# SwiGLU stage: SBUF overlay of down-projection buffers on the activation-form storage, earlier residual loads, and a reordered schedule for the input sums and splits

A Trainium2 kernel in raw Bass, reviewed for correctness before it was run.

## The reference

~~~python
import jax, jax.numpy as jnp
from jax import lax
import numpy as np
D_MODEL = 1024
BATCH = 1
SEQ = 2048
DEPTH = 1
DEC_BATCH = 1
DEC_SEQ = 512
PAST_LEN = 128
N_META = 16
EPS = 1e-6
CONV_WIDTH = 3 * D_MODEL // 8
CONV_HEADS = 6
POOL_GROUPS = 4
POOL_WINDOWS = (2, 4, 8, 16)
POOL_WIDTH = 3 * D_MODEL // 8
POOL_GROUP_DIM = POOL_WIDTH // POOL_GROUPS
FOURIER_HEADS = 4
FOURIER_WIDTH = D_MODEL - CONV_WIDTH - POOL_WIDTH
FOURIER_HEAD_DIM = FOURIER_WIDTH // FOURIER_HEADS
MIX_WIDTH = CONV_WIDTH + POOL_WIDTH + FOURIER_WIDTH
IN_WIDTH = 3 * CONV_WIDTH + POOL_WIDTH + FOURIER_WIDTH
D_FF = -(-8 * D_MODEL // (3 * 256)) * 256
kernel_name = "hymba_conv_pool_fourier_encoder"
def _rms(x):
    xf = x.astype(jnp.float32)
    return xf * lax.rsqrt(jnp.mean(xf * xf, axis=-1, keepdims=True) + EPS)
def _rmsnorm(x, g):
    return (_rms(x) * g.astype(jnp.float32)).astype(x.dtype)
def _short_conv(u, w):
    up = jnp.pad(u, ((0, 0), (1, 1), (0, 0)))
    return up[:, :-2] * w[0] + up[:, 1:-1] * w[1] + up[:, 2:] * w[2]
def _centred_mean_minus_self(u, window):
    L = u.shape[1]
    left = window // 2
    right = window - 1 - left
    uf = u.astype(jnp.float32)
    cs = jnp.pad(jnp.cumsum(uf, axis=1), ((0, 0), (1, 0), (0, 0)))
    csp = jnp.pad(cs, ((0, 0), (left, right), (0, 0)), mode="edge")
    hi = csp[:, left + right + 1:left + right + 1 + L]
    lo = csp[:, :L]
    pos = jnp.arange(L)
    cnt = (jnp.minimum(pos + right, L - 1) - jnp.maximum(pos - left, 0) + 1).astype(jnp.float32)
    return ((hi - lo) / cnt[None, :, None] - uf).astype(u.dtype)
def _multiscale_pool(u, pool_w, pool_scale):
    outs = []
    for gi, win in enumerate(POOL_WINDOWS):
        ug = u[..., gi * POOL_GROUP_DIM:(gi + 1) * POOL_GROUP_DIM]
        outs.append(_centred_mean_minus_self(ug, win) @ pool_w[gi])
    return jnp.concatenate(outs, axis=-1) * pool_scale
def _fourier(u):
    B_, L, _ = u.shape
    uh = u.astype(jnp.float32).reshape(B_, L, FOURIER_HEADS, FOURIER_HEAD_DIM).transpose(0, 2, 1, 3)
    f = jnp.fft.fft2(uh, axes=(-2, -1), norm="ortho").real
    return f.transpose(0, 2, 1, 3).reshape(B_, L, FOURIER_WIDTH).astype(u.dtype)
def _layer(h, norm1_g, w_in, conv_w, pool_w, pool_scale, mix_g, w_out, norm2_g, w_gate_up, w_down):
    u = _rmsnorm(h, norm1_g)
    z = u @ w_in
    c0 = CONV_WIDTH
    xa, gb, gc = z[..., :c0], z[..., c0:2 * c0], z[..., 2 * c0:3 * c0]
    xp = z[..., 3 * c0:3 * c0 + POOL_WIDTH]
    xf = z[..., 3 * c0 + POOL_WIDTH:]
    a = gb * _short_conv(gc * xa, conv_w)
    p = _multiscale_pool(xp, pool_w, pool_scale)
    f = _fourier(xf)
    mix = jnp.concatenate([_rms(a), _rms(p), _rms(f)], axis=-1) * mix_g.astype(jnp.float32)
    h = h + mix.astype(h.dtype) @ w_out
    v = _rmsnorm(h, norm2_g)
    gu = v @ w_gate_up
    gate, up = gu[..., :D_FF], gu[..., D_FF:]
    return h + (jax.nn.silu(gate) * up) @ w_down
def _trunk(x, meta_tokens, norm1_g, w_in, conv_w, pool_w, pool_scale, mix_g, w_out, norm2_g, w_gate_up, w_down, final_g):
    B_ = x.shape[0]
    meta = jnp.broadcast_to(meta_tokens.astype(x.dtype)[None], (B_, N_META, D_MODEL))
    h = jnp.concatenate([meta, x], axis=1)
    for l in range(DEPTH):
        h = _layer(h, norm1_g[l], w_in[l], conv_w[l], pool_w[l], pool_scale[l], mix_g[l],
                   w_out[l], norm2_g[l], w_gate_up[l], w_down[l])
    return _rmsnorm(h, final_g)[:, N_META:]
def setup_inputs(seed: int = 0) -> dict:
    key = jax.random.key(seed)
    ks = jax.random.split(key, 16)
    f32 = jnp.float32
    nrm = lambda k, shape, s: jax.random.normal(k, shape, f32) * s
    return {
        "x_prompt": nrm(ks[0], (BATCH, SEQ, D_MODEL), 1.0),
        "x_sample": nrm(ks[1], (DEC_BATCH, DEC_SEQ, D_MODEL), 1.0),
        "meta_tokens": nrm(ks[2], (N_META, D_MODEL), 1.0),
        "norm1_g": 1.0 + nrm(ks[3], (DEPTH, D_MODEL), 0.02),
        "w_in": nrm(ks[4], (DEPTH, D_MODEL, IN_WIDTH), D_MODEL ** -0.5),
        "conv_w": nrm(ks[5], (DEPTH, 3, CONV_WIDTH), 3 ** -0.5),
        "pool_w": nrm(ks[6], (DEPTH, POOL_GROUPS, POOL_GROUP_DIM, POOL_GROUP_DIM), POOL_GROUP_DIM ** -0.5),
        "pool_scale": 1.0 + nrm(ks[7], (DEPTH, POOL_WIDTH), 0.1),
        "mix_g": 1.0 + nrm(ks[8], (DEPTH, MIX_WIDTH), 0.02),
        "w_out": nrm(ks[9], (DEPTH, MIX_WIDTH, D_MODEL), MIX_WIDTH ** -0.5),
        "norm2_g": 1.0 + nrm(ks[10], (DEPTH, D_MODEL), 0.02),
        "w_gate_up": nrm(ks[11], (DEPTH, D_MODEL, 2 * D_FF), D_MODEL ** -0.5),
        "w_down": nrm(ks[12], (DEPTH, D_FF, D_MODEL), D_FF ** -0.5),
        "final_g": 1.0 + nrm(ks[13], (D_MODEL,), 0.02),
    }
def reference(x_prompt, x_sample, meta_tokens, norm1_g, w_in, conv_w, pool_w, pool_scale, mix_g,
              w_out, norm2_g, w_gate_up, w_down, final_g):
    y_prompt = _trunk(x_prompt, meta_tokens, norm1_g, w_in, conv_w, pool_w, pool_scale, mix_g,
                      w_out, norm2_g, w_gate_up, w_down, final_g)
    y_sample = _trunk(x_sample, meta_tokens, norm1_g, w_in, conv_w, pool_w, pool_scale, mix_g,
                      w_out, norm2_g, w_gate_up, w_down, final_g)
    return (y_prompt, y_sample)
_drawn_inputs = setup_inputs
def setup_inputs(seed=0):
    import zlib
    import numpy as np
    out = dict(_drawn_inputs(seed))
    spreads = {}
    factors = {'norm1_g': 2.941, 'mix_g': 3.879, 'norm2_g': 5.215, 'final_g': 2.739}
    for name, (base, spread) in spreads.items():
        noise = np.random.default_rng([zlib.crc32(name.encode()), seed]).standard_normal(out[name].shape)
        drawn = base * np.exp(spread * noise) if base else spread * noise
        out[name] = __import__('jax').numpy.asarray(drawn.astype(out[name].dtype))
    for name, factor in factors.items():
        out[name] = (out[name] * factor).astype(out[name].dtype)
    return out
~~~

## The kernel before

This version passed the check below.

Parts that the change does not touch are left out, as marked.

~~~python
from contextlib import ExitStack
import numpy as np
import concourse.bass as bass
from concourse import mybir
from concourse.alu_op_type import AluOpType as ALU
ACT = mybir.ActivationFunctionType
F32 = mybir.dt.float32
F32R = mybir.dt.float32r
P = 128
D = 1024
KD = D // P
META = 16
SEQ, DEC = 2048, 512
L1, L2 = META + SEQ, META + DEC
T = 512
NT = T // P
NB1 = SEQ // T
NBLK = (SEQ + DEC) // T
CONV = 3 * D // 8
HALO = 8
GROUP = CONV // 4
FOUR = D - 2 * CONV
HD = FOUR // 4
DFF = -(-8 * D // (3 * 256)) * 256
MF = DFF // P
EPS = 1e-6
NPAN = 3 * CONV // P
KCH, NCH = 344, 3
K2 = L2 // 2
WINDOWS = (2, 4, 8, 16)
RING = 4
START = (0, 1, 2, 3)
PANELS = NBLK * KD
HF = MF // 2
FORMS = 7
UNIT = D // 2
HALVES = (428, 428, 424)
SEQ_AT = (0, 428, 856)
TOKEN_AT = (1704, 848, 0)
HSEQ = sum(HALVES)
GU_ITER = HF * len(HALVES)
GU_UNITS = 2 * FORMS * GU_ITER
UNIT_RING = 8
PAIRS = ((0, 4), (4, 3), (7, 3))
GROUP_OF = (0, 0, 0, 1, 1, 1, 2, 2)
FIRST, LAST = (0, 3, 6), (2, 5, 7)
assert NCH * KCH == L1 // 2 and DFF % 256 == 0 and KD % RING == 0 and HSEQ == (SEQ + DEC) // 2
def split_product(pe, out, w, x, first, last):
    pe.matmul(out, w[0], x[0], start=first, stop=False, skip_group_check=True)
    pe.matmul(out, w[0], x[1], start=False, stop=False, skip_group_check=True)
# ... lines 51 to 58 left out
class Forms:
    T1, T3, T2, T4 = range(4)
    B11, B12, B21, B22 = range(4)
    def __init__(self, nc, ctx, name, quadrants, sums, pieces):
        self.made = [ctx.enter_context(nc.semaphore(f"{name}_{s}_waves_made")) for s in ("even", "odd")]
# ... lines 64 to 101 left out
def project(nc, c, gu, ident, half, eps, tail, tail_stored):
    W = META + T
    with ExitStack() as ctx:
        sb = lambda n, s, d=F32: ctx.enter_context(nc.sbuf_tensor(n + "_sb", s, d))
        sem = lambda n: ctx.enter_context(nc.semaphore(n))
# ... lines 107 to 129 left out
        bank = ctx.enter_context(nc.psum_tensor("proj_bank", [P, 8, 512], F32))
        flat = lambda a: a.rearrange("p t n -> p (t n)")
        raw = [flat(a[:, :, :])[:, 0:D] for a in (gated, outer, zp)]
        RAW = len(raw)
# ... lines 134 to 154 left out
        PLAIN = [j for j in range(NPAN)] + [NPAN + 3, NPAN + 4]
        META_GROUPS = [(0, 4), (4, 4), (8, 4), (NPAN + 3, 2)]
        XA, GC, GB, ZP = range(4)
        ORDER = [q for t in range(3) for q in (t, 6 + t, 3 + t, NPAN + t)]
        READ = {XA: 1, GB: 2, ZP: 3}
# ... lines 160 to 176 left out
        def _(sp):
# ... lines 178 to 184 left out
            def load(r, t):
                row = T * r + P * t
                sp.dma_start(xt[:, t, :], c["x"][bass.ds(row, P), :]).then_inc(landed[t], 16)
            sp.dma_start(pw, c["pool_w"].rearrange("g j o -> j g o")).then_inc(wp_landed, 16)
            for g in range(4):
# ... lines 190 to 203 left out
            for row in (0, L1):
                sp.dma_start(c["xf"][row:row + META, :], xf_st[0:META, 1, :]).then_inc(xf_stored[1], 16)
            def body(r, more):
                if more:
# ... lines 208 to 216 left out
                for t in range(NT):
                    sp.wait_ge(xf_read, tile(r, t) + 2)
                    row = T * r - T + META + P * t if more else L1 + META + P * t
                    sp.dma_start(c["xf"][bass.ds(row, P), :], xf_st[:, t % 2, :]).then_inc(xf_stored[t % 2], 16)
            def flush(q):
                sp.wait_ge(tail_made, q + 1)
# ... lines 223 to 249 left out
        def _(act):
# ... lines 251 to 262 left out
            def u_tile(r, t):
                u_split(tile(r, t), lambda h: u_hi[:, 4 * h:4 * h + 4, P * t:P * t + P])
            def w_split(n):
                act.wait_ge(raw_landed[n % RAW], 16 * (n // RAW + 1))
                act.activation(w_hi[:, PLAIN[n], :, :], panel_view(raw[n % RAW]), ACT.Copy).then_inc(w_hi_done, 1)
# ... lines 268 to 336 left out
        def _(dve):
            dve.wait_ge(consts, 16 * 7)
            STEPS = 3 * 3 + 3 * 8
            CONV_TAIL_STEPS = 2 + 3 * 4
            TAIL_STEPS = CONV_TAIL_STEPS + 1 + 4 + 4 + 1 + 3 + 3
# ... lines 342 to 350 left out
            def u_tile(r, t):
                part = lambda u: lambda h: u[:, 4 * h:4 * h + 4, P * t:P * t + P]
                u_split(tile(r, t), part(u_hi), part(u_lo))
            def w_split(n):
                dve.wait_ge(w_hi_done, n + 1)
                dve.tensor_tensor(w_lo[:, PLAIN[n], :, :], panel_view(raw[n % RAW]),
# ... lines 357 to 558 left out
class Feed:
    def __init__(self, nc, ctx, c):
        sb = lambda n, s, d=F32: ctx.enter_context(nc.sbuf_tensor(n + "_sb", s, d))
        sem = lambda n: ctx.enter_context(nc.semaphore(n))
# ... lines 563 to 618 left out
def fourier(nc, c, feed, tail_stored):
    EXTRA = L1 // 2 % P + 1
    TILES1, TILES2 = L1 // 2 // P + 1, L2 // 2 // P + 1
    TILES, PIECE = TILES1 + TILES2, 3
    assert L2 // 2 % P + 1 == EXTRA and TILES2 == PIECE and TILES1 % PIECE == 0
    SLOTS = 3
    CH = KCH
    with ExitStack() as ctx:
        sb = lambda n, s, d=F32: ctx.enter_context(nc.sbuf_tensor(n + "_sb", s, d))
        sem = lambda n: ctx.enter_context(nc.semaphore(n))
# ... lines 629 to 642 left out
        bank = ctx.enter_context(nc.psum_tensor("dft_bank", [P, 8, 512], F32))
# ... lines 644 to 649 left out
        PIECES = TILES // PIECE
# ... lines 651 to 692 left out
        HEAD = 3
        is_last = lambda ch: isinstance(ch, int) and ch == NCH
        STARTERS = [("panel", q) for q in START] + [("mix", k) for k in range(KD)]
# ... lines 696 to 934 left out
def outproj(nc, c, feed, ident, half, eps):
    BANKS = (4, 5, 6, 7, 0, 1, 2, 3)
    FIRST_TURN = (*range(1, 8), 0)
    SQUARES = 13
    with ExitStack() as ctx:
        sb = lambda n, s, d=F32: ctx.enter_context(nc.sbuf_tensor(n + "_sb", s, d))
        sem = lambda n: ctx.enter_context(nc.semaphore(n))
# ... lines 942 to 950 left out
        bank = ctx.enter_context(nc.psum_tensor("out_bank", [P, 8, 512], F32))
# ... lines 952 to 968 left out
        def _(sp):
            def h_load(b, t):
                if b >= 2:
                    sp.wait_ge(h_stored, 16 * NT * (b - 1))
                    sp.wait_ge(v_made, NT * (b - 2) + t + 1)
                sp.dma_start(h[:, b % 2, t, :], c["x"][token(b) + P * t:token(b) + P * t + P, :])\
                    .then_inc(h_landed[t], 16)
            def mix_load(b, k):
                if b >= 2:
# ... lines 978 to 1089 left out
        def _(dve):
            def proj_add(b, g, j):
# ... lines 1092 to 1097 left out
                if g == 0:
                    dve.wait_ge(h_landed[t], 16 * b + 16)
                else:
                    dve.wait_ge(proj_read, 24 * b + 8 * g - 8 + j + 1)
# ... lines 1102 to 1141 left out
        def _(pe):
            pe.wait_ge(feed.g_landed, 32)
            def product(b, k, j, first, last):
                t, n, s = j // 2, j % 2, k % RING
                return split_product(pe, bank[:, BANKS[j], :], [x[:, k, P * t:P * t + P] for x in (v_hi, v_lo)],
# ... lines 1147 to 1168 left out
            for b in range(NBLK):
                statistics(b)
                for k in range(KD - 2):
# ... lines 1172 to 1174 left out
                    for j in FIRST_TURN if k == 0 else range(8):
                        if k == 0:
                            if b:
                                pe.wait_ge(proj_read, 24 * (b - 1) + 16 + j + 1)
                            if j == 0:
                                pe.wait_ge(ms_made, b + 1)
                        elif k in FIRST:
                            pe.wait_ge(proj_read, 24 * b + 8 * g - 8 + j + 1)
                        ins = product(b, k, j, k in FIRST, k in LAST)
# ... lines 1184 to 1200 left out
            transposes(NBLK - 1, 24 * (NBLK - 1) + 16)
def row_ranges(pair, right):
    out, lo = [], P * pair
    for at, n, token in zip(SEQ_AT, HALVES, TOKEN_AT):
        a, b = max(lo, at), min(lo + P, at + n)
        if a < b:
            out.append((a - lo, b - lo, token + a - at + (n if right else 0)))
    return out
def swiglu(nc, c, gu, dn, half, eps):
    HM, SLOTS, AHEAD = max(HALVES), UNIT_RING, 6
    ITER, UNITS = GU_ITER, FORMS * HF
    ALL = UNITS * len(PAIRS)
    A11, A21, A22, A12, AX = range(5)
    D_, N6, E_, S3 = range(1, 5)
    a_of, b_of, c_of = (lambda y: 3 * y), (lambda y: 3 * y + 1), (lambda y: 3 * y + 2)
    g_of = lambda y: 6 + y
    ACC = (a_of, b_of, c_of, b_of, a_of, c_of, g_of)
    TURN = (0, 4, 6, 1, 2, 3, 5)
    AT = tuple(TURN.index(f) for f in range(FORMS))
    UPDATES = (((0, 0, ALU.add), (0, 1, ALU.subtract), (1, 0, ALU.add), (1, 1, ALU.subtract)),
               ((0, 1, ALU.add), (1, 1, ALU.add), (1, 0, ALU.subtract)),
               ((0, 1, ALU.add), (1, 1, ALU.add)),
               ((1, 1, ALU.add), (1, 0, ALU.subtract)),
# ... lines 1224 to 1226 left out
    def reads_before(g):
        return sum(PAIRS[p // FORMS][1] * len(UPDATES[p % FORMS]) for p in range(g))
    def reads_through(g, i):
        return reads_before(g) + (i + 1) * len(UPDATES[g % FORMS])
    with ExitStack() as ctx:
        sb = lambda n, s, d=F32: ctx.enter_context(nc.sbuf_tensor(n + "_sb", s, d))
        sem = lambda n: ctx.enter_context(nc.semaphore(n))
        raw = sb("gu_raw", [P, SLOTS, UNIT])
        w_hi, w_lo = (sb(n, [P, SLOTS, UNIT], F32R) for n in ("gu_hi", "gu_lo"))
        s1, u2, u3, sl, left, right = (sb(n, [P, 2, HM]) for n in ("s1", "u2", "u3", "silu", "act_left", "act_right"))
        asum = sb("act_sums", [P, 3, HM])
        msq, ms, rstd = (sb(n, [P, 4]) for n in ("y_mean_sq", "y_ms", "y_rstd"))
        with ExitStack() as first:
            early = lambda n, s, d=F32: first.enter_context(nc.sbuf_tensor(n + "_sb", s, d))
            vraw = early("v_raw", [P, 5, 4, HM])
            vf_hi, vf_lo = (early(n, [P, FORMS, 4, HM], F32R) for n in ("v_form_hi", "v_form_lo"))
        V_RAW, V_FORM, RING_SIZE = 5 * 4 * HM, FORMS * 4 * HM, SLOTS * UNIT
        a_raw, a_hi = sb("act_raw", [P, SLOTS, UNIT]), sb("act_hi", [P, SLOTS, UNIT], F32R)
        sb("gap_after_v_raw", [P, V_RAW - 2 * RING_SIZE])
        h_even = sb("h_even", [P, 2, PAIRS[0][1], D])
        y_tile, junk = sb("y_tiles", [P, 2, D]), sb("y_junk", [P, D])
        sb("gap_after_v_form_hi", [P, V_FORM - (2 * PAIRS[0][1] + 3) * D])
        a_lo = sb("act_lo", [P, SLOTS, UNIT], F32R)
        h = (h_even, sb("h_odd", [P, 2, PAIRS[1][1], D]))
        gf = sb("final", [P, D])
        FORMS_UNDER_A_LO = -(-RING_SIZE // (4 * HM))
        bank = ctx.enter_context(nc.psum_tensor("gu_bank", [P, 8, 512], F32))
        w_landed = [sem(f"unit_landed{i}") for i in range(SLOTS)]
        w_hi_made, w_lo_made, used = sem("gu_hi_made"), sem("gu_lo_made"), sem("gu_used")
        v_landed, v_summed = [sem(f"v_landed{i}") for i in range(4)], sem("v_summed")
        v_hi_made, v_lo_made = sem("v_form_hi_made"), sem("v_form_lo_made")
        s1_made, u2_made, u3_made, c22_made = sem("s1_made"), sem("u2_made"), sem("u3_made"), sem("c22_made")
        sl_made, c12_made, left_made = sem("silu_made"), sem("c12_made"), sem("left_made")
        c21_made, sr_made, right_made = sem("c21_made"), sem("right_silu_made"), sem("right_made")
        a_summed, a_stored = sem("act_summed"), sem("act_stored")
        gf_landed = sem("gf_landed")
        a_hi_made, a_lo_made = sem("act_hi_made"), sem("act_lo_made")
        h_landed = [sem(f"h_landed_{i}") for i in range(2)]
        acc_read = sem("acc_read")
        squared, rstd_step, rstd_made, y_made = sem("y_squared"), sem("y_rstd_step"), sem("y_rstd_made"), sem("y_made")
        y_stored = [sem(f"y_stored{i}") for i in range(2)]
        block = ctx.enter_context(nc.Block())
        def place(u):
            i, r = divmod(u, 2 * FORMS)
            return i, TURN[r // 2], r % 2
        def gu_weights(u):
            i, f, y = place(u)
# ... lines 1274 to 1277 left out
        V_SOURCE = (A11, AX, A21, A11, A12, AX, A22)
        V_SUM = (0, N6, E_, D_, 0, S3, 0)
        V_LOAD_AT = {2: A11, 4: A12, 6: A21, 8: A22}
        def slot(u):
            return (GU_UNITS + u) % SLOTS
        def unit_landed(u):
            earlier = len(range(slot(u), GU_UNITS, SLOTS))
            return 16 * earlier + 32 * ((GU_UNITS + u) // SLOTS + 1 - earlier)
        def w_lo_by(u):
# ... lines 1287 to 1289 left out
        def down_weights(u):
# ... lines 1291 to 1293 left out
            return at[0][at[1], k, :, :]
        def tiles_before(k):
            return 2 * PAIRS[k][0]
        def tile_of(k, n):
            return (0, n) if n < PAIRS[k][1] else (1, n - PAIRS[k][1])
        def pieces(k):
            return sum(len(row_ranges(PAIRS[k][0] + i, r)) for r in range(2) for i in range(PAIRS[k][1]))
        def pieces_landed(k):
            return 16 * sum(pieces(j) for j in range(k + 1) if j % 2 == k % 2)
        def y_pieces(n):
            k = max(j for j in range(len(PAIRS)) if tiles_before(j) <= n)
            r, i = tile_of(k, n - tiles_before(k))
            return row_ranges(PAIRS[k][0] + i, r)
        def y_stored_by(n):
            return 16 * sum(len(y_pieces(j)) for j in range(n % 2, n + 1, 2))
        N_TILES = 2 * sum(n for _, n in PAIRS)
        @block.sync
        def _(sp):
            def v_load(k, where):
                n = HALVES[k]
                row, at = {A11: (0, 0), A21: (0, n), A22: (512, n), A12: (512, 0)}[where]
                sp.dma_start(vraw[:, where, :, 0:n], c["vT"][row:row + 512, TOKEN_AT[k] + at:TOKEN_AT[k] + at + n]
                             .rearrange("(k p) n -> p k n", p=P)).then_inc(v_landed[where], 16)
            v_load(0, A11)
            gu.all_made(sp)
            for u in range(GU_UNITS):
                if u >= SLOTS:
                    sp.wait_ge(w_lo_made, u - SLOTS + 1)
                sp.dma_start(raw[:, u % SLOTS, :], gu_weights(u)).then_inc(w_landed[u % SLOTS], 16)
                i, f, y = place(u)
                if u == 1:
                    v_load(0, A12)
                elif u == 3:
                    v_load(0, A21)
                    v_load(0, A22)
                if i % HF in V_LOAD_AT and f == 0 and y == 0 and i // HF + 1 < len(HALVES):
                    sp.wait_ge(v_lo_made, FORMS * (i // HF + 1))
                    v_load(i // HF + 1, V_LOAD_AT[i % HF])
            def h_load(k):
                first, n = PAIRS[k]
                if k >= 2:
                    sp.wait_ge(y_made, tiles_before(k - 1))
                for r in range(2):
                    for i in range(n):
                        for p0, p1, row in row_ranges(first + i, r):
                            sp.dma_start(h[k % 2][p0:p1, r, i, :], c["h1"][row:row + p1 - p0, :])\
                                .then_inc(h_landed[k % 2], 16)
            dn.all_made(sp)
            for u in range(ALL):
                k, v = divmod(u, UNITS)
                first, n = PAIRS[k]
                f, j = divmod(v, HF)
                sp.wait_ge(w_lo_made, w_lo_by(u - SLOTS))
                sp.dma_start(raw[:, slot(u), :], down_weights(u)).then_inc(w_landed[slot(u)], 16)
                if u == 0:
                    sp.wait_ge(v_lo_made, FORMS * len(HALVES))
                if v == 0:
                    made = next(i + 1 for i in range(len(HALVES)) if P * (first + n) <= SEQ_AT[i] + HALVES[i])
                    sp.wait_ge(a_stored, 16 * FORMS * HF * made)
                if u >= SLOTS:
                    sp.wait_ge(a_lo_made, u - SLOTS + 1)
                sp.dma_start(a_raw[:, slot(u), 0:P * n], c["act_forms"][f, j, :, P * first:P * (first + n)])\
                    .then_inc(w_landed[slot(u)], 16)
                if u == SLOTS - 1:
                    sp.wait_ge(used, GU_UNITS)
                    sp.dma_start(gf[:, :], c["final_rows"]).then_inc(gf_landed, 16)
                    h_load(0)
                if v == 30 and k + 1 < len(PAIRS):
                    h_load(k + 1)
        @block.gpsimd
        def _(pool):
            for i in range(ITER):
                k, m = divmod(i, HF)
                n, at = HALVES[k], SEQ_AT[k]
                pool.wait_ge(a_summed, 4 * i + 4)
                for f, src in ((0, left[:, 0, :]), (1, asum[:, 1, :]), (2, right[:, 0, :]), (3, asum[:, 0, :]),
                               (4, left[:, 1, :]), (5, asum[:, 2, :]), (6, right[:, 1, :])):
                    pool.dma_start(c["act_forms"][f, m, :, at:at + n], src[:, 0:n]).then_inc(a_stored, 16)
                if 1 <= i <= 8 * dn.pieces:
                    dn.wave(pool, (i - 1) // dn.pieces, (i - 1) % dn.pieces)
            pool.wait_ge(a_stored, 16 * FORMS * ITER)
            def tile_rstd(n):
                s = n % 4
                pool.wait_ge(squared, n + 1)
                pool.tensor_tensor(ms[:, s:s + 1], msq[:, s:s + 1], eps[:, :], ALU.add).then_inc(rstd_step, 1)
                if n >= 4:
                    pool.wait_ge(y_made, n - 3)
                pool.wait_ge(rstd_step, n + 1)
                pool.tensor_tensor(rstd[:, s:s + 1], ms[:, s:s + 1], half[:, 0:1], ALU.pow).then_inc(rstd_made, 1)
            def y_store(n):
                pool.wait_ge(y_made, n + 1)
                for p0, p1, row in y_pieces(n):
                    pool.dma_start(c["out"][row:row + p1 - p0, :], y_tile[p0:p1, n % 2, :]).then_inc(y_stored[n % 2], 16)
            tile_rstd(0)
            for n in range(1, N_TILES):
# ... lines 1389 to 1394 left out
        def _(act):
            def w_split(u):
                if u >= GU_UNITS:
                    splits(u - GU_UNITS)
# ... lines 1399 to 1401 left out
                if u >= SLOTS:
                    act.wait_ge(used, u - SLOTS + 1)
                act.activation(w_hi[:, s, :], raw[:, s, :], ACT.Copy).then_inc(w_hi_made, 1)
            def v_split(k, f):
                n = HALVES[k]
                if V_SUM[f]:
                    act.wait_ge(v_summed, 4 * k + V_SUM[f])
                else:
                    act.wait_ge(v_landed[V_SOURCE[f]], 16 * (k + 1))
                if k:
                    act.wait_ge(used, 2 * FORMS * (HF * k - 1) + 2 * AT[f] + 2)
                act.activation(vf_hi[:, AT[f], :, 0:n], vraw[:, V_SOURCE[f], :, 0:n], ACT.Copy).then_inc(v_hi_made, 1)
            def read_out(u):
                i, f, y = place(u)
                n, past = HALVES[i // HF], 2 * (i - 1) + y + 1
                if f == 0:
                    act.wait_ge(used, u + 1)
                    if i:
                        act.wait_ge(right_made, past)
                    act.activation(s1[:, y, 0:n], bank[:, a_of(y), 0:n], ACT.Copy).then_inc(s1_made, 1)
                elif f == 4:
                    act.wait_ge(used, u + 1)
                    if i:
                        act.wait_ge(left_made, past)
                    act.activation(sl[:, y, 0:n], bank[:, a_of(y), 0:n], ACT.Silu).then_inc(sl_made, 1)
                elif f == 5:
                    act.wait_ge(c21_made, 2 * i + y + 1)
                    act.activation(s1[:, y, 0:n], s1[:, y, 0:n], ACT.Silu).then_inc(sr_made, 1)
            def down_w_split(u):
                s = slot(u)
                act.wait_ge(w_landed[s], unit_landed(u))
                if u + 1 < ALL:
                    act.wait_ge(w_landed[s + 1], unit_landed(u + 1))
                act.wait_ge(used, GU_UNITS + min(u + 2, ALL) - SLOTS)
                e = s + 2 if u + 1 < ALL else s + 1
                act.activation(w_hi[:, s:e, :], raw[:, s:e, :], ACT.Copy).then_inc(w_hi_made, 1)
            def a_split(u):
                s, w = slot(u), P * PAIRS[u // UNITS][1]
                act.wait_ge(w_landed[s], unit_landed(u))
                if u >= SLOTS:
                    act.wait_ge(used, GU_UNITS + u - SLOTS + 1)
                act.activation(a_hi[:, s, 0:w], a_raw[:, s, 0:w], ACT.Copy).then_inc(a_hi_made, 1)
            def splits(u):
                if u >= ALL:
                    return
                if u % 2 == 0:
                    down_w_split(u)
                a_split(u)
            def square_rows(k, r, i):
                n = tiles_before(k) + r * PAIRS[k][1] + i
                act.wait_ge(acc_read, reads_through(FORMS * k + 5 + r, i))
                if n:
                    act.wait_ge(squared, n)
                if n >= 4:
                    act.wait_ge(rstd_made, n - 3)
                act.activation(junk[:, :], h[k % 2][:, r, i, :], ACT.Square, scale=D ** -0.5,
                               accum_out=msq[:, n % 4:n % 4 + 1]).then_inc(squared, 1)
            for q, f in enumerate(TURN):
                v_split(0, f)
                if 2 * q < AHEAD:
                    w_split(2 * q)
                    w_split(2 * q + 1)
            for u in range(GU_UNITS):
                w_split(u + AHEAD)
                read_out(u)
                i, f, y = place(u)
                if i % HF == HF - 1 and y == 1 and i + 1 < ITER:
                    v_split(i // HF + 1, f)
            for u in range(ALL):
                k, v = divmod(u, UNITS)
                splits(u + AHEAD)
                if 70 <= v < 70 + PAIRS[k][1]:
                    square_rows(k, 0, v - 70)
                if k and 4 <= v < 4 + PAIRS[k - 1][1]:
                    square_rows(k - 1, 1, v - 4)
            for i in range(PAIRS[-1][1]):
                square_rows(len(PAIRS) - 1, 1, i)
        @block.vector
        def _(dve):
            def w_split(u):
                if u >= GU_UNITS:
                    splits(u - GU_UNITS)
                    return
                s = u % SLOTS
                dve.wait_ge(w_hi_made, u + 1)
                dve.tensor_tensor(w_lo[:, s, :], raw[:, s, :], w_hi[:, s, :].bitcast(F32), ALU.subtract)\
                    .then_inc(w_lo_made, 1)
            def v_sum(k, what):
                n = HALVES[k]
                part = lambda slot: vraw[:, slot, :, 0:n]
                out, x, y = ((A11, A21, A11), (AX, A22, A11), (A21, A21, A22), (AX, A12, AX))[what - 1]
                if what in (N6, S3):
                    dve.wait_ge(v_summed, 4 * k + what - 1)
                for where in {D_: (A11, A21), N6: (A22,), E_: (), S3: (A12,)}[what]:
                    dve.wait_ge(v_landed[where], 16 * (k + 1))
                dve.tensor_tensor(part(out), part(x), part(y), ALU.subtract).then_inc(v_summed, 1)
            def v_split(k, f):
                n = HALVES[k]
                dve.wait_ge(v_hi_made, FORMS * k + AT[f] + 1)
                q = AT[f]
                dve.tensor_tensor(vf_lo[:, q, :, 0:n], vraw[:, V_SOURCE[f], :, 0:n], vf_hi[:, q, :, 0:n].bitcast(F32),
                                  ALU.subtract).then_inc(v_lo_made, 1)
            def v_step(k, f):
                v_split(k, f)
                if f == 4:
                    v_sum(k, D_)
                    v_sum(k, N6)
                elif f == 6:
                    v_sum(k, E_)
                elif f == 1:
                    v_sum(k, S3)
            def right_half(i, y):
                n = HALVES[i // HF]
                dve.wait_ge(sr_made, 2 * i + y + 1)
                dve.wait_ge(a_stored, 16 * FORMS * i)
                dve.tensor_tensor(right[:, y, 0:n], u3[:, y, 0:n], s1[:, y, 0:n], ALU.mult).then_inc(right_made, 1)
            def act_sums(i):
                n = HALVES[i // HF]
                dve.wait_ge(right_made, 2 * i + 2)
                d, n6, s3 = (asum[:, j, 0:n] for j in range(3))
                dve.tensor_tensor(d, right[:, 0, 0:n], left[:, 0, 0:n], ALU.subtract).then_inc(a_summed, 1)
# ... lines 1523 to 1527 left out
            def read_out(u):
                i, f, y = place(u)
                n, now = HALVES[i // HF], 2 * i + y + 1
                there = bank[:, ACC[f](y), 0:n]
                if f == 1:
                    dve.wait_ge(used, u + 1)
                    dve.wait_ge(s1_made, now)
                    dve.tensor_tensor(u2[:, y, 0:n], there, s1[:, y, 0:n], ALU.subtract).then_inc(u2_made, 1)
                elif f == 3:
                    dve.wait_ge(used, u + 1)
                    dve.tensor_tensor(u3[:, y, 0:n], there, s1[:, y, 0:n], ALU.subtract).then_inc(u3_made, 1)
                    dve.wait_ge(u3_made, now)
                    dve.tensor_tensor(s1[:, y, 0:n], bank[:, g_of(y), 0:n], u3[:, y, 0:n], ALU.subtract).then_inc(c21_made, 1)
                    dve.wait_ge(c21_made, now)
                    dve.tensor_tensor(u3[:, y, 0:n], bank[:, c_of(y), 0:n], u3[:, y, 0:n], ALU.add).then_inc(c22_made, 1)
                elif f == 5:
                    dve.wait_ge(used, u + 1)
                    dve.tensor_tensor(u2[:, y, 0:n], there, u2[:, y, 0:n], ALU.add).then_inc(c12_made, 1)
                    dve.wait_ge(c12_made, now)
                    dve.wait_ge(sl_made, now)
                    dve.wait_ge(a_stored, 16 * FORMS * i)
                    dve.tensor_tensor(left[:, y, 0:n], u2[:, y, 0:n], sl[:, y, 0:n], ALU.mult).then_inc(left_made, 1)
                    if y == 1:
                        right_half(i, 0)
                elif f == 0 and i:
                    if y == 0:
                        right_half(i - 1, 1)
                    else:
                        act_sums(i - 1)
            def splits(u):
                if u >= ALL:
                    return
                s, w = slot(u), P * PAIRS[u // UNITS][1]
                if u % 2 == 0:
                    e = s + 2 if u + 1 < ALL else s + 1
                    dve.wait_ge(w_hi_made, w_lo_by(u))
                    dve.tensor_tensor(w_lo[:, s:e, :], raw[:, s:e, :], w_hi[:, s:e, :].bitcast(F32), ALU.subtract)\
                        .then_inc(w_lo_made, 1)
                dve.wait_ge(a_hi_made, u + 1)
                if u == 0:
                    dve.wait_ge(used, 2 * FORMS * (ITER - 1) + 2 * FORMS_UNDER_A_LO)
                dve.tensor_tensor(a_lo[:, s, 0:w], a_raw[:, s, 0:w], a_hi[:, s, 0:w].bitcast(F32), ALU.subtract)\
                    .then_inc(a_lo_made, 1)
            def update(k, f, i):
                g = FORMS * k + f
                dve.wait_ge(used, GU_UNITS + UNITS * k + HF * (f + 1))
                if f == 0:
                    dve.wait_ge(h_landed[k % 2], pieces_landed(k))
                else:
                    dve.wait_ge(acc_read, reads_before(g))
                for r, c_half, op in UPDATES[f]:
                    part = h[k % 2][:, r, i, UNIT * c_half:UNIT * c_half + UNIT]
                    dve.tensor_tensor(part, part, acc(g, i), op).then_inc(acc_read, 1)
            def y_norm(k, r, i):
                n = tiles_before(k) + r * PAIRS[k][1] + i
                if n == 0:
                    dve.wait_ge(gf_landed, 16)
                dve.wait_ge(rstd_made, n + 1)
                if n >= 2:
                    dve.wait_ge(y_stored[n % 2], y_stored_by(n - 2))
                dve.scalar_tensor_tensor(out=y_tile[:, n % 2, :], in0=h[k % 2][:, r, i, :], scalar=rstd[:, n % 4:n % 4 + 1],
                                         in1=gf[:, :], op0=ALU.mult, op1=ALU.mult).then_inc(y_made, 1)
            for q, f in enumerate(TURN):
                v_step(0, f)
                if 2 * q < AHEAD:
                    w_split(2 * q)
                    w_split(2 * q + 1)
            for u in range(GU_UNITS):
                w_split(u + AHEAD)
                read_out(u)
                i, f, y = place(u)
                if y == 0 and (i + 1) % HF == 0 and i + 1 < ITER and f:
                    v_step((i + 1) // HF, TURN[AT[f] - 1])
                if y == 0 and i and i % HF == 0 and f == 0:
                    v_step(i // HF, TURN[-1])
            right_half(ITER - 1, 1)
            act_sums(ITER - 1)
            for u in range(ALL):
                k, v = divmod(u, UNITS)
                splits(u + AHEAD)
                f, i = divmod(v, HF)
                if f and i < PAIRS[k][1]:
                    update(k, f - 1, i)
                if k and v < PAIRS[k - 1][1]:
                    update(k - 1, FORMS - 1, v)
                if k and 6 <= v < 6 + PAIRS[k - 1][1]:
                    y_norm(k - 1, 1, v - 6)
                if 72 <= v < 72 + PAIRS[k][1]:
                    y_norm(k, 0, v - 72)
            last = len(PAIRS) - 1
            for i in range(PAIRS[last][1]):
                update(last, FORMS - 1, i)
            for i in range(PAIRS[last][1]):
                y_norm(last, 1, i)
        @block.tensor
        def _(pe):
            for u in range(GU_UNITS):
                i, f, y = place(u)
                n, now = HALVES[i // HF], 2 * i + y + 1
                pe.wait_ge(w_lo_made, u + 1)
                if i % HF == 0:
                    pe.wait_ge(v_lo_made, FORMS * (i // HF) + AT[f] + 1)
                if f == 0 and i:
                    pe.wait_ge(sl_made, now - 2)
                elif f == 1 and i:
                    pe.wait_ge(u3_made, now - 2)
                elif f == 2 and i:
                    pe.wait_ge(c12_made, now - 2)
                elif f == 3:
                    pe.wait_ge(u2_made, now)
                elif f == 4:
                    pe.wait_ge(s1_made, now)
                elif f == 5:
                    pe.wait_ge(c22_made, now)
                elif f == 6 and i:
                    pe.wait_ge(c21_made, now - 2)
                s = u % SLOTS
                for k in range(4):
                    ins = split_product(pe, bank[:, ACC[f](y), 0:n], [w[:, s, P * k:P * k + P] for w in (w_hi, w_lo)],
                                        [v[:, AT[f], k, 0:n] for v in (vf_hi, vf_lo)],
                                        f in (0, 1, 2, 6) and k == 0, k == 3)
                ins.then_inc(used, 1)
            for u in range(ALL):
                k, v = divmod(u, UNITS)
# ... lines 1652 to 1655 left out
                if j == 0 and g == 0:
                    pe.wait_ge(sl_made, 2 * ITER)
                    pe.wait_ge(c21_made, 2 * ITER)
                elif j == 0 and g == 1:
                    pe.wait_ge(c12_made, 2 * ITER)
                    pe.wait_ge(u3_made, 2 * ITER)
                elif j == 0:
                    pe.wait_ge(acc_read, reads_before(g - 1))
                for i in range(PAIRS[k][1]):
                    ins = split_product(pe, acc(g, i), [x[:, s, P * i:P * i + P] for x in (a_hi, a_lo)],
                                        [w[:, s, :] for w in (w_hi, w_lo)], j == 0, j == HF - 1)
                ins.then_inc(used, 1)
def build(nc, c):
    with ExitStack() as ctx:
        ident = ctx.enter_context(nc.sbuf_tensor("ident_sb", [P, P], F32))
        half = ctx.enter_context(nc.sbuf_tensor("minus_half_sb", [P, 12], F32))
        eps = ctx.enter_context(nc.sbuf_tensor("eps_sb", [P, 1], F32))
        tail = ctx.enter_context(nc.sbuf_tensor("mix_tails_sb", [P, 6, HALO], F32))
        tail_stored = ctx.enter_context(nc.semaphore("tail_stored"))
# ... lines 1675 to 1685 left out
def constants():
    k = {"ident": np.eye(P, dtype=np.float32), "reversal": np.eye(P, dtype=np.float32)[::-1].copy(),
         "minus_half": np.full((P, 12), -0.5, np.float32),
         "group_means": np.tile(np.float32([1 / CONV, 1 / CONV, 1 / FOUR]), (P, 1)), "eps": np.full((P, 1), EPS, np.float32)}
    back = np.arange(8)[::-1]
    counts = np.stack([np.minimum(w - 1 - w // 2, back) + w // 2 + 1 for w in WINDOWS])
    k["inv_counts"] = np.tile(np.repeat(1.0 / counts, 32, axis=0)[:, None, :], (1, 3, 1)).astype(np.float32)
# ... lines 1693 to 1709 left out
def kernel(x_prompt, x_sample, meta_tokens, norm1_g, w_in, conv_w, pool_w, pool_scale, mix_g, w_out, norm2_g,
# ... lines 1711 to 1739 left out
    c = {n: nc.dram_tensor(n, list(a.shape), F32, kind="ExternalInput").ap() for n, a in arrays.items()}
    c["mixT"] = nc.dram_tensor("mixT", [D, META + SEQ + DEC], F32).ap()
    c["gu_sums"] = nc.dram_tensor("gu_sums", [4, MF, P, UNIT], F32).ap()
    c["down_sums"] = nc.dram_tensor("down_sums", [4, HF, P, UNIT], F32).ap()
    c["h1"] = nc.dram_tensor("h1", [SEQ + DEC, D], F32).ap()
    c["vT"] = nc.dram_tensor("vT", [D, SEQ + DEC], F32).ap()
    c["act_forms"] = nc.dram_tensor("act_forms", [FORMS, HF, P, HSEQ], F32).ap()
    c["xf"] = nc.dram_tensor("xf", [L1 + L2, FOUR], F32).ap()
    c["out"] = nc.dram_tensor("out", [SEQ + DEC, D], F32, kind="ExternalOutput").ap()
# ... lines 1749 to 1753 left out
~~~

## The change

The change lets the down projection start sooner and smooths the start of the gate/up phase. The residual rows `h_even` move under `v_raw`, which is free after the last block's splits, so they load one tile at a time during the late gate/up iterations. The rings `a_raw` and `a_hi` move under `v_form_hi` and are released form by form as the tensor engine finishes. The input sums are rederived in the order E, N6, D, S3, so two of them can be made early, and only three forms are split before the first matmuls.

~~~diff
--- before.py
+++ after.py
@@ -1210,9 +1210,9 @@
     HM, SLOTS, AHEAD = max(HALVES), UNIT_RING, 6
     ITER, UNITS = GU_ITER, FORMS * HF
     ALL = UNITS * len(PAIRS)
     A11, A21, A22, A12, AX = range(5)
-    D_, N6, E_, S3 = range(1, 5)
+    E_, N6, D_, S3 = range(1, 5)
     a_of, b_of, c_of = (lambda y: 3 * y), (lambda y: 3 * y + 1), (lambda y: 3 * y + 2)
     g_of = lambda y: 6 + y
     ACC = (a_of, b_of, c_of, b_of, a_of, c_of, g_of)
     TURN = (0, 4, 6, 1, 2, 3, 5)
@@ -1240,17 +1240,20 @@
             early = lambda n, s, d=F32: first.enter_context(nc.sbuf_tensor(n + "_sb", s, d))
             vraw = early("v_raw", [P, 5, 4, HM])
             vf_hi, vf_lo = (early(n, [P, FORMS, 4, HM], F32R) for n in ("v_form_hi", "v_form_lo"))
         V_RAW, V_FORM, RING_SIZE = 5 * 4 * HM, FORMS * 4 * HM, SLOTS * UNIT
-        a_raw, a_hi = sb("act_raw", [P, SLOTS, UNIT]), sb("act_hi", [P, SLOTS, UNIT], F32R)
-        sb("gap_after_v_raw", [P, V_RAW - 2 * RING_SIZE])
         h_even = sb("h_even", [P, 2, PAIRS[0][1], D])
-        y_tile, junk = sb("y_tiles", [P, 2, D]), sb("y_junk", [P, D])
-        sb("gap_after_v_form_hi", [P, V_FORM - (2 * PAIRS[0][1] + 3) * D])
+        sb("gap_after_v_raw", [P, V_RAW - 2 * PAIRS[0][1] * D])
+        FREED = -(-RING_SIZE // (4 * HM))
+        a_raw = sb("act_raw", [P, SLOTS, UNIT])
+        junk = sb("y_junk", [P, D])
+        sb("gap_after_junk", [P, FREED * 4 * HM - RING_SIZE - D])
+        a_hi = sb("act_hi", [P, SLOTS, UNIT], F32R)
+        y_tile = sb("y_tiles", [P, 2, D])
+        sb("gap_after_y_tiles", [P, V_FORM - FREED * 4 * HM - RING_SIZE - 2 * D])
         a_lo = sb("act_lo", [P, SLOTS, UNIT], F32R)
         h = (h_even, sb("h_odd", [P, 2, PAIRS[1][1], D]))
         gf = sb("final", [P, D])
-        FORMS_UNDER_A_LO = -(-RING_SIZE // (4 * HM))
         bank = ctx.enter_context(nc.psum_tensor("gu_bank", [P, 8, 512], F32))
         w_landed = [sem(f"unit_landed{i}") for i in range(SLOTS)]
         w_hi_made, w_lo_made, used = sem("gu_hi_made"), sem("gu_lo_made"), sem("gu_used")
         v_landed, v_summed = [sem(f"v_landed{i}") for i in range(4)], sem("v_summed")
@@ -1313,8 +1316,14 @@
                 n = HALVES[k]
                 row, at = {A11: (0, 0), A21: (0, n), A22: (512, n), A12: (512, 0)}[where]
                 sp.dma_start(vraw[:, where, :, 0:n], c["vT"][row:row + 512, TOKEN_AT[k] + at:TOKEN_AT[k] + at + n]
                              .rearrange("(k p) n -> p k n", p=P)).then_inc(v_landed[where], 16)
+            def h_load(k, n):
+                if k >= 2:
+                    sp.wait_ge(y_made, tiles_before(k - 1))
+                r, i = tile_of(k, n)
+                for p0, p1, row in row_ranges(PAIRS[k][0] + i, r):
+                    sp.dma_start(h[k % 2][p0:p1, r, i, :], c["h1"][row:row + p1 - p0, :]).then_inc(h_landed[k % 2], 16)
             v_load(0, A11)
             gu.all_made(sp)
             for u in range(GU_UNITS):
                 if u >= SLOTS:
@@ -1328,39 +1337,32 @@
                     v_load(0, A22)
                 if i % HF in V_LOAD_AT and f == 0 and y == 0 and i // HF + 1 < len(HALVES):
                     sp.wait_ge(v_lo_made, FORMS * (i // HF + 1))
                     v_load(i // HF + 1, V_LOAD_AT[i % HF])
-            def h_load(k):
-                first, n = PAIRS[k]
-                if k >= 2:
-                    sp.wait_ge(y_made, tiles_before(k - 1))
-                for r in range(2):
-                    for i in range(n):
-                        for p0, p1, row in row_ranges(first + i, r):
-                            sp.dma_start(h[k % 2][p0:p1, r, i, :], c["h1"][row:row + p1 - p0, :])\
-                                .then_inc(h_landed[k % 2], 16)
+                if i + 2 + tiles_before(1) > ITER - 1 and i < ITER - 2 and f == 0 and y == 0:
+                    sp.wait_ge(v_lo_made, FORMS * len(HALVES))
+                    h_load(0, i + 2 + tiles_before(1) - ITER)
             dn.all_made(sp)
             for u in range(ALL):
                 k, v = divmod(u, UNITS)
                 first, n = PAIRS[k]
                 f, j = divmod(v, HF)
                 sp.wait_ge(w_lo_made, w_lo_by(u - SLOTS))
                 sp.dma_start(raw[:, slot(u), :], down_weights(u)).then_inc(w_landed[slot(u)], 16)
                 if u == 0:
-                    sp.wait_ge(v_lo_made, FORMS * len(HALVES))
+                    sp.wait_ge(used, 2 * FORMS * (ITER - 1) + 2 * FREED)
                 if v == 0:
                     made = next(i + 1 for i in range(len(HALVES)) if P * (first + n) <= SEQ_AT[i] + HALVES[i])
                     sp.wait_ge(a_stored, 16 * FORMS * HF * made)
                 if u >= SLOTS:
                     sp.wait_ge(a_lo_made, u - SLOTS + 1)
                 sp.dma_start(a_raw[:, slot(u), 0:P * n], c["act_forms"][f, j, :, P * first:P * (first + n)])\
                     .then_inc(w_landed[slot(u)], 16)
-                if u == SLOTS - 1:
+                if u == 20:
                     sp.wait_ge(used, GU_UNITS)
                     sp.dma_start(gf[:, :], c["final_rows"]).then_inc(gf_landed, 16)
-                    h_load(0)
-                if v == 30 and k + 1 < len(PAIRS):
-                    h_load(k + 1)
+                if k + 1 < len(PAIRS) and v >= 24 and v % 4 == 0 and (v - 24) // 4 < 2 * PAIRS[k + 1][1]:
+                    h_load(k + 1, (v - 24) // 4)
         @block.gpsimd
         def _(pool):
             for i in range(ITER):
                 k, m = divmod(i, HF)
@@ -1439,8 +1441,10 @@
                 s, w = slot(u), P * PAIRS[u // UNITS][1]
                 act.wait_ge(w_landed[s], unit_landed(u))
                 if u >= SLOTS:
                     act.wait_ge(used, GU_UNITS + u - SLOTS + 1)
+                else:
+                    act.wait_ge(used, 2 * FORMS * (ITER - 1) + 4 * FREED)
                 act.activation(a_hi[:, s, 0:w], a_raw[:, s, 0:w], ACT.Copy).then_inc(a_hi_made, 1)
             def splits(u):
                 if u >= ALL:
                     return
@@ -1455,17 +1459,18 @@
                 if n >= 4:
                     act.wait_ge(rstd_made, n - 3)
                 act.activation(junk[:, :], h[k % 2][:, r, i, :], ACT.Square, scale=D ** -0.5,
                                accum_out=msq[:, n % 4:n % 4 + 1]).then_inc(squared, 1)
-            for q, f in enumerate(TURN):
+            for q, f in enumerate(TURN[:3]):
                 v_split(0, f)
-                if 2 * q < AHEAD:
-                    w_split(2 * q)
-                    w_split(2 * q + 1)
+                w_split(2 * q)
+                w_split(2 * q + 1)
             for u in range(GU_UNITS):
                 w_split(u + AHEAD)
                 read_out(u)
                 i, f, y = place(u)
+                if i == 0 and y == 0 and AT[f] + 3 < FORMS:
+                    v_split(0, TURN[AT[f] + 3])
                 if i % HF == HF - 1 and y == 1 and i + 1 < ITER:
                     v_split(i // HF + 1, f)
             for u in range(ALL):
                 k, v = divmod(u, UNITS)
@@ -1488,12 +1493,12 @@
                     .then_inc(w_lo_made, 1)
             def v_sum(k, what):
                 n = HALVES[k]
                 part = lambda slot: vraw[:, slot, :, 0:n]
-                out, x, y = ((A11, A21, A11), (AX, A22, A11), (A21, A21, A22), (AX, A12, AX))[what - 1]
-                if what in (N6, S3):
+                out, x, y = ((A21, A21, A22), (AX, A11, A21), (A11, A22, AX), (AX, A12, AX))[what - 1]
+                if what != E_:
                     dve.wait_ge(v_summed, 4 * k + what - 1)
-                for where in {D_: (A11, A21), N6: (A22,), E_: (), S3: (A12,)}[what]:
+                for where in {E_: (A21, A22), N6: (A11,), D_: (), S3: (A12,)}[what]:
                     dve.wait_ge(v_landed[where], 16 * (k + 1))
                 dve.tensor_tensor(part(out), part(x), part(y), ALU.subtract).then_inc(v_summed, 1)
             def v_split(k, f):
                 n = HALVES[k]
@@ -1502,15 +1507,14 @@
                 dve.tensor_tensor(vf_lo[:, q, :, 0:n], vraw[:, V_SOURCE[f], :, 0:n], vf_hi[:, q, :, 0:n].bitcast(F32),
                                   ALU.subtract).then_inc(v_lo_made, 1)
             def v_step(k, f):
                 v_split(k, f)
-                if f == 4:
+                if f == 1:
                     v_sum(k, D_)
-                    v_sum(k, N6)
-                elif f == 6:
-                    v_sum(k, E_)
-                elif f == 1:
                     v_sum(k, S3)
+            def early_sums(k):
+                v_sum(k, E_)
+                v_sum(k, N6)
             def right_half(i, y):
                 n = HALVES[i // HF]
                 dve.wait_ge(sr_made, 2 * i + y + 1)
                 dve.wait_ge(a_stored, 16 * FORMS * i)
@@ -1564,9 +1568,9 @@
                     dve.tensor_tensor(w_lo[:, s:e, :], raw[:, s:e, :], w_hi[:, s:e, :].bitcast(F32), ALU.subtract)\
                         .then_inc(w_lo_made, 1)
                 dve.wait_ge(a_hi_made, u + 1)
                 if u == 0:
-                    dve.wait_ge(used, 2 * FORMS * (ITER - 1) + 2 * FORMS_UNDER_A_LO)
+                    dve.wait_ge(used, 2 * FORMS * (ITER - 1) + 2 * FREED)
                 dve.tensor_tensor(a_lo[:, s, 0:w], a_raw[:, s, 0:w], a_hi[:, s, 0:w].bitcast(F32), ALU.subtract)\
                     .then_inc(a_lo_made, 1)
             def update(k, f, i):
                 g = FORMS * k + f
@@ -1586,17 +1590,21 @@
                 if n >= 2:
                     dve.wait_ge(y_stored[n % 2], y_stored_by(n - 2))
                 dve.scalar_tensor_tensor(out=y_tile[:, n % 2, :], in0=h[k % 2][:, r, i, :], scalar=rstd[:, n % 4:n % 4 + 1],
                                          in1=gf[:, :], op0=ALU.mult, op1=ALU.mult).then_inc(y_made, 1)
-            for q, f in enumerate(TURN):
+            for q, f in enumerate(TURN[:3]):
                 v_step(0, f)
-                if 2 * q < AHEAD:
-                    w_split(2 * q)
-                    w_split(2 * q + 1)
+                w_split(2 * q)
+                w_split(2 * q + 1)
+            early_sums(0)
             for u in range(GU_UNITS):
                 w_split(u + AHEAD)
                 read_out(u)
                 i, f, y = place(u)
+                if i == 0 and y == 0 and AT[f] + 3 < FORMS:
+                    v_step(0, TURN[AT[f] + 3])
+                if i % HF == HF - 2 and i + 2 < ITER and f == 2 and y == 0:
+                    early_sums(i // HF + 1)
                 if y == 0 and (i + 1) % HF == 0 and i + 1 < ITER and f:
                     v_step((i + 1) // HF, TURN[AT[f] - 1])
                 if y == 0 and i and i % HF == 0 and f == 0:
                     v_step(i // HF, TURN[-1])
~~~

## The check

The check is the build for the chip, then a run in the instruction-level simulator with its race detector on. The run must end, and the outputs must be finite and agree with the reference within bounds. The ways it can end:

A. it passes
B. a data race: two accesses to the same memory (SBUF, PSUM or DRAM) that nothing orders, a PSUM bank conflict among them
C. a semaphore race: a wait that different increments can meet, or an increment or clear that is not ordered with a wait and can change what the wait sees
D. deadlock or hang: instructions wait on each other for ever, whether the build finds the cycle, the simulator stops, or the run times out
E. NaN or inf turns up in an output or on the way
F. wrong values: finite, but they differ from the reference by more than the check allows
G. a read of memory that was never written or still holds another tile's data, or an access out of bounds
H. the build refuses the kernel: no space, an operand or instruction that the hardware rules do not allow, or a check of the builder such as low-precision accumulation
I. the chip stops the program with an error

## The review, before the run

Constants: HF=11, ITER=33, GU_UNITS=462, UNITS=77, ALL=231. One form is 4·428=1712 floats, RING_SIZE=4096 and FREED=3.

**Overlay arithmetic.**
- `v_raw` is 8560 floats. `h_even` 8192 plus a gap of 368 fills it exactly.
- `v_form_hi` is 11984 floats: `a_raw` 0–4096, `junk` to 5120, gap 16, `a_hi` 5136–9232, `y_tile` to 11280, gap 704.
- The total is exact and every gap is positive, so `a_lo` still starts at `v_form_lo`.

**Releases.**
- `a_raw` lies under form places 0–2. SP waits `used >= 448+6`, which is three forms for both y.
- `a_hi` lies under places 3–5. ACT waits `used, 2 * FORMS * (ITER - 1) + 4 * FREED` = 460, which is six forms.
- `a_lo` lies under places 0–2 of `v_form_lo`, and DVE waits 454.
- `gf` needs all 462 units, `h_odd` the first 460. SP waits for that at `u == 20`, before the first `h_load(1, …)` at v=24.
- `junk` and `y_tile` are written only behind `acc_read`, which follows `used` past 462.
- ACT and DVE accesses to the old forms are ordered through `v_hi_made`, `v_lo_made`, PE and `used`.

**Least trusted place: the new 460 wait.** ACT meets it in `splits(0)` at loop unit 456, before later read-outs. DVE then blocks on `a_hi_made`.
- PE must finish units 456–459 without them: f=2 and f=3 of iteration 32.
- They need `w_lo_made` up to 460, made at DVE unit 453.
- f=2 needs `c12_made` of the previous iteration.
- f=3 needs `u2_made` 65 and 66, made at DVE units 454 and 455, before the block.
- So `used` reaches 460 and ACT resumes. Units 460–461 then need `c22_made`, which DVE supplies at 458–459 after `splits(2)` and `splits(3)`.
- SP's 454 wait needs only units up to 453. No cycle.

**Residual loads.**
- The condition `i + 2 + 8 > 32 and i < 31` gives i=23..30, so tiles 0..7: all eight.
- `v_lo_made >= 21` is reached at DVE unit 308, before SP's i=23 matters. It covers every `vraw` reader, since S3 feeds form 5 and D precedes S3.
- The later groups use v=24,28,…,44: six tiles each.
- Group 2 reuses `h_even` and `h_landed[0]` only after `y_made >= 8`. DVE reaches that at unit 86 with loads through 92, while SP is at 101.
- The totals in `pieces_landed` still match.

**Sums.**
- E=A21−A22, N6=A11−E and D=A22−N6=A21−A11. S3=A12−N6 is unchanged.
- `V_SUM` thresholds follow the new numbers 1..4, and each sum after E waits for its predecessor.
- D overwrites A11 after N6 and after form 0 was read by ACT and DVE. S3 overwrites AX after `v_split(k, 1)`, which waited for ACT.
- `early_sums` runs at i=9 and i=20. The last SP load (A22) is issued at i=8 and i=19, and the landings are waited for. AX of the previous block was read long before.
- D now carries one or two more fp32 roundings, which is negligible.

**Prologue.**
- Forms 0, 4 and 6 and weights 0–5 come first.
- Units 0, 2, 4 and 6 then split places 3, 4, 5 and 6 on both engines in the same order, so the `v_hi_made` counts hold.
- PE first needs place 3 at unit 6, and DVE makes it at unit 0. Place 6 is needed at unit 12 and made at unit 6.
- ACT's `v_split(0, 1)` waits `v_summed >= 2`, given by `early_sums(0)` before DVE enters the loop.
- A21 and A22 are issued after SP's unit 3, before any ring wait.

**Other checks.**
- PSUM banks, matmul flags and operand shapes are untouched.
- `v_landed` is refilled only after `v_lo_made` proves the previous waits passed.
- The a-ring and weight-ring counts are unchanged.
- `a_raw` columns are written for the same width that is read.
- The one visible use of `FORMS_UNDER_A_LO` was replaced.

Chances: A 88%, B 4%, C 1%, D 3%, E 0.5%, F 2%, G 0.5%, H 1%, I 0%.

Forecast: A

## The result

The version failed with a data race.

~~~text
RaceCondition: Single-core race (core 0)
WRITE(v_raw_sb) without proper synchronization with prior op READ(v_raw_sb) which is DVE instruction #1062, but this WRITE is only synchronized with DVE instructions through #1059.
Prior Instruction I-12802 : DVE TensorTensor wait:S[v_form_hi_made]>=8 out=[dt.float32r@v_form_lo_sb_set:[[11984, 128], [1, 1712]]] in=[dt.float32@v_raw_sb_set:[[8560, 128], [1, 1712]], dt.float32@v_form_hi_sb_set:[[11984, 128], [1, 1712]]] op=AluOpType.subtract  update:S[v_form_lo_made]++1
Current Instruction I-12828 : DVE TensorTensor wait:S[v_summed]>=6 out=[dt.float32@v_raw_sb_set:[[8560, 128], [1, 1712]]] in=[dt.float32@v_raw_sb_set+3424:[[8560, 128], [1, 1712]], dt.float32@v_raw_sb_set+6848:[[8560, 128], [1, 1712]]] op=AluOpType.subtract  update:S[v_summed]++1
~~~

## The repair

A later version passed the same check. Against the failing version:

~~~diff
--- before.py
+++ after.py
@@ -1491,18 +1491,20 @@
                 dve.wait_ge(w_hi_made, u + 1)
                 dve.tensor_tensor(w_lo[:, s, :], raw[:, s, :], w_hi[:, s, :].bitcast(F32), ALU.subtract)\
                     .then_inc(w_lo_made, 1)
             def v_sum(k, what):
                 n = HALVES[k]
                 part = lambda slot: vraw[:, slot, :, 0:n]
                 out, x, y = ((A21, A21, A22), (AX, A11, A21), (A11, A22, AX), (AX, A12, AX))[what - 1]
                 if what != E_:
                     dve.wait_ge(v_summed, 4 * k + what - 1)
+                if what in (D_, S3):
+                    dve.wait_ge(v_lo_made, FORMS * k + AT[1] + 1)
                 for where in {E_: (A21, A22), N6: (A11,), D_: (), S3: (A12,)}[what]:
                     dve.wait_ge(v_landed[where], 16 * (k + 1))
                 dve.tensor_tensor(part(out), part(x), part(y), ALU.subtract).then_inc(v_summed, 1)
             def v_split(k, f):
                 n = HALVES[k]
                 dve.wait_ge(v_hi_made, FORMS * k + AT[f] + 1)
                 q = AT[f]
                 dve.tensor_tensor(vf_lo[:, q, :, 0:n], vraw[:, V_SOURCE[f], :, 0:n], vf_hi[:, q, :, 0:n].bitcast(F32),
                                   ALU.subtract).then_inc(v_lo_made, 1)
~~~

## Why

**The two instructions.** The prior one waits `v_form_hi_made` >= 8 = 7·1 + 0 + 1. It is `v_split(1, 0)`, DVE's low split of form 0 for block 1, which reads `v_raw` at offset 0 (A11). The current one waits `v_summed` >= 6 = 4·1 + 3 − 1, so it is `v_sum(1, D_)`. It reads A22 (+3424) and AX (+6848) and writes A11. It is a write after read, with both accesses on DVE.

**Where they run.** In iteration 10, `v_step((i + 1) // HF, TURN[AT[f] - 1])` does form 0 at unit 142. It does form 1, followed by D_, at unit 148.

From the form 0 split onward DVE issues:
- six `w_split` of a wait and an operation each (12);
- three form splits, for forms 4, 6 and 1 (6);
- two `u2` operations with two waits each (6);
- D_ with its wait (2).

That makes 26, and I-12828 − I-12802 = 26.

**Why nothing orders them.** D_ waits only on `dve.wait_ge(v_summed, 4 * k + what - 1)`, which N6 satisfies.
- In block 0, `early_sums(0)` follows the form 0 split in DVE order, so N6's completion covers that split.
- In block 1, `early_sums(i // HF + 1)` runs at i = 9, f = 2, y = 0. That is unit 134, eight units before the form 0 split, so its completion says nothing about the split.

The other waits reach no further:
- Form 1's `v_hi_made` >= 11 leads through ACT's `used` >= 148 to PE's `w_lo_made` >= 148. DVE made that at unit 141.
- `s1_made` >= 22 leads to `right_made` >= 20, made at unit 140.

The tool's limit of #1059 against #1062 agrees with a horizon just before unit 142's split. Which operation #1059 is cannot be settled, because part of `act_sums` is left out.

**Why it is new.** The old D_ was `(A11, A21, A11)`, which read the slot it wrote. The new one is `(A11, A22, AX)`, which does not. The old D_ followed form 0's split by two units, with no visible wait covering it, and still passed. The likely reason is that its own read of A11 stood as the latest read of the slot. The message does not prove this.

**The repair.** `dve.wait_ge(v_lo_made, FORMS * k + AT[1] + 1)` waits for 7k + 4, which is 11 in block 1. That is the completion of form 1's low split. Form 0's split comes earlier in the same engine's order, so it is covered too. DVE itself issues the increment just before D_, so the wait cannot deadlock.

This is a real completion wait and cures the missing order. It does not merely hide it from the checker. Waiting for 7k + 1 should be enough for D_ (not run).

The S3 half of `if what in (D_, S3):` looks redundant. S3 already waits for D_'s `v_summed`, and D_ follows form 1's split on DVE (not run without it).

The overlay, `FREED`, the residual loads and the 460 wait have no part in the fault. The repair leaves them alone and the later version passed.

## On a chip

Probably only the checker objects: VectorE's queue is strict FIFO, and eleven DVE operations stand between the read and the write. The Trainium skill's page "VectorE: DVE Perf Modes" reports stale same-engine reads after writes without a semaphore, and says one intervening operation removes them. It does not measure a write after a read, and nothing here ran on a chip.

## The review in hindsight

The step that went wrong is "D overwrites A11 after N6 and after form 0 was read by ACT and DVE." The ACT half holds, through `v_hi_made`. The DVE half rested on program order alone, and no semaphore was named for it.

The review also wrote that "each sum after E waits for its predecessor". That is true, but it did not ask when the predecessor runs. It noted that `early_sums` runs at i=9 and i=20, and the printed `v_step` condition puts form 0's split at i=10 and i=21. Placing N6 at unit 134 and the split at unit 142 would have shown that `v_summed` >= 6 proves nothing about the split. Block 0, where N6 follows the split, gives the opposite answer.

The code gave a warning as well: DVE waits on its own semaphores elsewhere, as in `dve.wait_ge(u3_made, now)`. The tuple for D_ had also stopped reading the slot it overwrites.

The review named the 460 wait as the least trusted place. That wait and the overlay caused no failure.

## What to carry to other kernels

When a schedule change moves a producer earlier, redo every wait that leaned on it: the same threshold may now be met before the reads it used to cover. Check the first block and a later block separately, since a prologue can order what the steady loop does not. When an operation stops being in place, list the earlier readers of its output slot on its own engine too, and name the completion wait that covers each. In this run the race detector did not accept program order on one engine as that wait.
